# A change to a kernel

A Trainium2 kernel in raw Bass. Each change is traced through the code before it is run; then its result is given, and at the end why.

## The inputs

From the reference program:

~~~python
D_MODEL = 1024
BATCH = 1
SEQ = 256
DEPTH = 2
N_MIXERS = 2
PLE_DIM = 256
FFN_HIDDEN = ((8 * D_MODEL // 3 + 255) // 256) * 256
DA_HEADS = 8
DA_HEAD_DIM = D_MODEL // (2 * DA_HEADS)
Q_BLOCK = 128
NA_HEADS = 16
NA_HEAD_DIM = D_MODEL // NA_HEADS
GRID_W = 64
NA_KR = 8
NA_KC = 16
NORM_EPS = 1e-6
SUBLN_EPS = 1e-5
N_HEADS = 16
HEAD_DIM = D_MODEL // N_HEADS
HD = N_HEADS * HEAD_DIM
D_FF = ((8 * D_MODEL + 3 * 256 - 1) // (3 * 256)) * 256
BLOCK_Q = 128
N_A = DEPTH // 2
N_B = DEPTH - N_A
EPS = 1e-6
_drawn_inputs = setup_inputs
def setup_inputs(seed=0):
    out = dict(first_inputs(seed))
    for name, value in second_inputs(seed + 1).items():
        if name != "x":
            out[name + "_2"] = value
    return out
def setup_inputs(seed=0):
    import zlib
    import numpy as np
    out = dict(_drawn_inputs(seed))
    spreads = {}
    factors = {'norm_ple': 5.791,
     'da_lambda_k1': 8.0,
     'da_lambda_q2': 8.0,
     'na_b_qkv': 3.836,
     'attn_norm_g_2': 2.789,
     'shared_norm_g_2': 3.397,
     'shared_b_f_2': 5.372,
     'shared_k_norm_g_2': 8.0,
     'fox_q_norm_g_2': 8.0,
     'ple_norm_g_2': 8.0}
    for name, (base, spread) in spreads.items():
        noise = np.random.default_rng([zlib.crc32(name.encode()), seed]).standard_normal(out[name].shape)
        drawn = base * np.exp(spread * noise) if base else spread * noise
        out[name] = __import__('jax').numpy.asarray(drawn.astype(out[name].dtype))
    for name, factor in factors.items():
        out[name] = (out[name] * factor).astype(out[name].dtype)
    return out
~~~

## The kernel

This version passes the check below. Parts that the changes do not touch are left out, as marked.

~~~python
from contextlib import ExitStack
import math
import concourse.bass as bass
from concourse import mybir
F32 = mybir.dt.float32
F32R = mybir.dt.float32r
BF16 = mybir.dt.bfloat16
ALU = mybir.AluOpType
ACT = mybir.ActivationFunctionType
AX_X = mybir.AxisListType.X
P = 128
S = 256
T = S // P
D = 1024
KB = D // P
F = 2816
GC_COLS = 256
NG = F // GC_COLS
PD = 256
HG = 4
L_DA, L_NA, L_SB, L_FX = range(4)
LAYERS = 4
SCALE = 0.125
# ... lines 24 to 28 left out
RING = 6
# ... lines 30 to 40 left out
QK_UNITS, V_UNITS = KB // 2, KB // 4
GROUP_UNITS = QK_UNITS + V_UNITS
# ... lines 43 to 46 left out
U_FFN = U_GU0 + 4
U_DOWN_LAST = U_FFN + 6 * (NG - 1)
U_PROJ = U_DOWN_LAST + 2
U_GATE = U_PROJ + 2
UNITS = U_GATE + KB
G_WO, G_DOWN, G_GATE, GROUPS = 4, 5, 6, 7
def outs(b, L, g):
    if b < 2:
        return GROUPS * L + g
    return (GROUPS - HG // 2) * L + (g // 2 if g < G_WO else g - HG // 2)
def count(labels):
    return {x: n + 1 for n, x in enumerate(labels)}
PE_STEPS = {
    L_DA: [["evacqk"], ["turnqk"], ["scores0"], ["scores1"], [], ["turnp0"], ["pv0", "turnp1"], ["pv1*"], ["turno*"]],
    L_NA: [["evacqk"], ["turnqk"], ["scores0"], ["scores1"], [], ["turnp0"], ["turnp1"], ["pvt*"]],
    L_SB: [["evacqk"], ["turnqk"], ["scores0"], ["scores1"], [], ["turnp0"], ["turnp1"], ["pvt*"]],
    L_FX: [["evacqk"], [], ["turnqk0", "turnqk1/"], ["scores0"], ["scores1"], ["turnp0"], ["turnp1"], ["pvt*"]],
}
ACT_STEPS = {
    L_DA: [["evacqk"], ["turnqk"], [], ["exp0"], ["exp1"], ["turnp0"], ["pv0", "turnp1"], ["pv1*"], ["turno*"]],
    L_NA: [["evacqk"], ["turnqk"], [], ["exp0"], ["exp1"], ["turnp0"], ["turnp1"], ["pvt*"]],
    L_SB: [["evacqk"], ["turnqk"], [], ["exp0"], ["exp1"], ["turnp0"], ["turnp1"], ["pvt*"]],
# ... lines 69 to 79 stand in the diff
V_WAITS = {L_DA: {"pv0": 8, "pv1": 9, "turno": 10}, L_NA: {"pvt": 8}, L_SB: {"pvt": 8}, L_FX: {"pvt": 8}}
LAST_PV = 6
def last_steps(tables):
    place = "/" if tables is PE_STEPS else "+"
    return [["turnp1", "pv0", "pv1" + place], ["turno" + place], [], [], []]
def steps(tables, L, s, place="front"):
    found = []
    for j in (range(HG) if L == L_FX and s == GROUP_UNITS + QK_UNITS else range(HG)[::-1]):
# ... lines 88 to 102 left out
def keys(L, t):
    return P if L >= L_SB and t == 0 else S
def split_scores(L):
    return L < L_SB
def p_blocks(L, t):
    n = keys(L, t) // P
    if L == L_DA:
        return [(0, b, k) for b in range(2) for k in range(n)]
# ... lines 111 to 116 stand in the diff
def halves_at(r):
    return (2 * r, 2 * r + 1)
def turn_events():
    ev = []
    for L in range(LAYERS):
        for s in range(UNITS):
            for n, first in enumerate((0, U_GU0, U_GATE - 1)):
                if s in (first, first + 1) and (L, n) != (0, 0):
# ... lines 125 to 132 stand in the diff
                    ev += [("p", L, j, t, n) for n in range(len(p_blocks(L, t)) // 4)]
                elif name in ("pv0", "pv1"):
                    ev.append(("pv", L, j, int(name[-1])))
                elif name in ("turno", "pvt"):
                    ev.append(("o", L, j))
            if U_FFN <= s < U_DOWN_LAST and (s - U_FFN) % 6 == 1:
                ev += [("g", L, (s - U_FFN) // 6, t) for t in range(T)]
# ... lines 140 to 143 left out
EV = {x: n for n, x in enumerate(EV_LIST)}
SPLIT = count([x for x in EV_LIST if x[0] in ("x", "o", "g") or x[0] == "qk" and split_scores(x[1])])
NORMS = [(L, n) for L in range(2) for n in range(3)] + [(1, 3)] + [(L, n) for L in range(2, 4) for n in range(3)]
NORM = count(NORMS)
# ... lines 148 to 151 left out
GAIN_SHARED, GAIN_SUB, GAIN_K, GAIN_Q, GAIN_FINAL, GAIN_ROWS = 96, 104, 105, 106, 107, 115
# ... lines 153 to 175 left out
def build(nc, a, out):
    ctx = ExitStack()
    with ctx:
        def sb(name, shape, dt=F32):
            return ctx.enter_context(nc.sbuf_tensor(name, shape, dt))
        def ps(name, shape):
            return ctx.enter_context(nc.psum_tensor(name, shape, F32))
        def sem(name):
            return ctx.enter_context(nc.semaphore(name))
        raw = sb("raw", [P, RING, 1024])
        whi = sb("whi", [P, RING, 1024], F32R)
        wlo = sb("wlo", [P, RING, 1024], F32R)
        h = sb("h", [P, T, D])
        xhi = sb("xhi", [P, KB, S], F32R)
        xlo = sb("xlo", [P, KB, S], F32R)
# ... lines 191 to 194 left out
        qklo = split_qg
# ... lines 196 to 198 left out
        qkv = sb("qkv", [P, 2, T, 768])
        qkT = sb("qkT", [P, 4, S], F32R)
        z = sb("z", [P, T, 1024])
        aT = sb("aT", [P, T, 1024])
        bias = sb("bias", [P, T, HG, 1024])
        x_t = aT[:, :, :].rearrange("p t c -> p (t c)").rearrange("p (k s) -> p k s", s=S)
        o = sb("o", [P, T, 256])
        nab = sb("nab", [P, 2, 768])
        fin_gain = sb("fin_gain", [P, D])
# ... lines 208 to 216 stand in the diff
        mx = sb("mx", [P, T, 4])
        sums = sb("sums", [P, T, 4])
        rsum = sb("rsum", [P, T, 4])
        lamc = sb("lamc", [P, T, 2])
        ss_o = sb("ss_o", [P, T, 2])
        r_o = sb("r_o", [P, T, 2])
        ss_h = sb("ss_h", [P, T, 8])
# ... lines 224 to 229 stand in the diff
        wf = sb("wf", [P, KB, 16])
        wfg = sb("wfg", [P, KB, 16])
        wfhi = sb("wfhi", [P, KB, 16], F32R)
        wflo = sb("wflo", [P, KB, 16], F32R)
        bf = sb("bf", [P, 16])
# ... lines 235 to 242 left out
        rpb_dram = nc.dram_tensor("rpb_scratch", (120, 2, RPB_ROW), F32, kind="Internal").ap()
        nfc_dram = nc.dram_tensor("nfc_scratch", (16, S), F32, kind="Internal").ap()
        acc = [ps(f"acc{b}", [P, 512]) for b in range(4)]
        sc = ps("sc", [P, 2, 512])
        tb = [ps(f"turn{b}", [P, 512]) for b in range(2)]
        weights_in = [sem(f"weights_in{i}") for i in range(RING)]
        iota_ready, dist_ready = sem("iota_ready"), sem("dist_ready")
        part_in = [sem(f"part_in{i}") for i in range(4)]
        hi_done, lo_done, unit_done = sem("hi_done"), sem("lo_done"), sem("unit_done")
        acc_done = sem("acc_done")
        bank_out = [sem(f"bank_out{b}") for b in range(4)]
# ... lines 254 to 259 stand in the diff
        turn_out = [sem(f"turn_out{b}") for b in range(2)]
        x_in, nab_in = [sem(f"x_in{t}") for t in range(T)], [sem(f"nab_in{i}") for i in range(2)]
        x_t_in, x_t_hi, x_t_lo = [sem(f"x_t_in{n}") for n in range(len(X_PARTS))], sem("x_t_hi"), sem("x_t_lo")
        gains_in, side_in, misc_in = sem("gains_in"), sem("side_in"), sem("misc_in")
        side_hi, side_lo, lam_loaded = sem("side_hi"), sem("side_lo"), sem("lam_loaded")
        gains_ready = sem("gains_ready")
        consts, zero_ready = sem("consts"), sem("zero_ready")
        scaled_ready = sem("scaled_ready")
        ss_ready, rstd_ready, fin_ready = sem("ss_ready"), sem("rstd_ready"), sem("fin_ready")
        scores_done, z_ready, mx_ready, e_ready = (sem("scores_done"), sem("z_ready"), sem("mx_ready"),
                                                   sem("e_ready"))
        p_ready = sem("p_ready")
        a_ready, sp_ready, arg_ready = sem("a_ready"), sem("sp_ready"), sem("arg_ready")
        so_ready, ro_ready = sem("so_ready"), sem("ro_ready")
        rpb_load, rpb_store = sem("rpb_load"), sem("rpb_store")
        bias_ready, rpb_in = sem("bias_ready"), sem("rpb_in")
        sq_ready, sh_ready, rh_ready = sem("sq_ready"), sem("sh_ready"), sem("rh_ready")
        lam_dot, lam_exp = sem("lam_dot"), sem("lam_exp")
        wf_g, wf_hi, wf_ready = sem("wf_g"), sem("wf_hi"), sem("wf_ready")
        f_ready, f_sp, nfc_ready, nfc_store, nfc_load = (sem("f_ready"), sem("f_sp"), sem("nfc_ready"),
                                                         sem("nfc_store"), [sem(f"nfc_load{j}") for j in range(HG)])
        act_link, dve_link, pool_link = sem("act_link"), sem("dve_link"), sem("pool_link")
        out_stored = sem("out_stored")
        def acc_wait(eng, L, g, b, last):
            jobs = HG + HG // 2
            if g < HG:
                done, own = g + (g + b // 2) // 2 + 1, b % 2 == 0
            else:
                done, own = jobs + 3 * (g - HG) + b + 1, b < 3
            if own:
                eng.wait_ge(acc_done, (jobs + 3 * (GROUPS - HG)) * L + done)
            else:
                eng.wait_ge(unit_done, UNITS * L + last + 1)
        def wait_out(eng, e):
            eng.wait_ge(turn_out[e % 2], e // 2 + 1)
        def rs(L, n, t):
# ... lines 296 to 309 left out
        def _(sp):
# ... lines 311 to 333 left out
            def gu_parts(L, u, b, c0):
                gate, up, at = gate_up(L)
                dst = raw[:, u % RING, :].rearrange("p (k s c) -> p s k c", k=2, s=2)
                parts = []
                for sx, (w, off) in enumerate(((gate, 0), (up, at))):
                    src = w[2 * b * P:(2 * b + 2) * P, bass.ds(c0 + off, GC_COLS)]
                    parts.append((dst[:, sx], src.rearrange("(k p) c -> p k c", p=P), 1))
                return parts
            for L in range(LAYERS):
# ... lines 343 to 371 left out
                with sp.Fori(0, NG - 1) as i:
# ... lines 373 to 375 left out
                    for b in range(2):
                        u = base + U_FFN + 4 + b
                        src = down_w[L].rearrange("(g k p) c -> g k p c", k=2, p=P)[bass.ds(i, 1), b]
                        load(u, [(raw[:, u % RING, :], src.rearrange("g p c -> p (g c)"), 2)], i)
                def proj_parts(u, half):
                    dst = raw[:, u % RING, :].rearrange("p (k c) -> p k c", k=2)
# ... lines 382 to 398 left out
        def _(pool):
            links = [0]
            def link(ins):
                links[0] += 1
                ins.then_inc(pool_link, 1)
                pool.wait_ge(pool_link, links[0])
# ... lines 405 to 411 left out
            def alibi(j):
                pool.wait_ge(dist_ready, T)
                for blk in range(2):
                    slope = 2.0 ** -(2 * j + blk + 1)
                    for t in range(T):
                        for par in range(2):
                            at = par * 512 + blk * 256
                            last = pool.tensor_scalar(bias[:, t, j, at:at + S], dist[:, t, :], -slope, 1.0 / SCALE,
# ... lines 420 to 452 left out
            def load_nab(j):
                src = a["na_b_qkv"].rearrange("a (s c) -> a s c", s=3)[:, :, j * 256:j * 256 + 256]
# ... lines 455 to 477 left out
            def rpb_gather(t, r2, j):
                for par in range(2):
                    src = bass.AP(tensor=rpb_dram.tensor,
                                  offset=((4 * j + par) * 15 + 7 - 2 * t - r2) * RPB_ROW + 15 - 63,
                                  ap=[[1, 64], [2 * 15 * RPB_ROW, 2], [1, 256]])
                    dst = bias[64 * r2:64 * r2 + 64, t, j, par * 512:par * 512 + 512]
                    pool.dma_start(dst.rearrange("p (x c) -> p x c", x=2), src).then_inc(rpb_in, 16)
            def rpb_window(t, j):
                for par in range(2):
                    b = bias[:, t, j, par * 512:par * 512 + 512].rearrange("p (r c) -> p r c", c=64)
                    last = pool.tensor_tensor(b, b, window[:, ::-1].unsqueeze(1).to_broadcast([P, 8, 64]), ALU.add)
                return last
            alibi(0)
            for L in range(LAYERS):
# ... lines 492 to 497 stand in the diff
                    alibi(1)
                    alibi(2)
                if L == L_FX:
                    head_rms(0)
                    pool.wait_ge(nfc_store, 16)
                for s in range(U_GU0):
                    if L == L_NA and s < U_WO and s % GROUP_UNITS == 0:
                        j = s // GROUP_UNITS
                        if j >= 2:
                            pool.wait_ge(bank_out[3], outs(3, L, 2))
# ... lines 508 to 522 left out
                if L == L_DA:
                    pool.wait_ge(rpb_store, 16)
                    pool.wait_ge(z_ready, ATT[(L_DA, HG - 1, T - 1)])
                    pieces = [(t, j) for t in range(T) for j in range(HG)]
                    for n, (t, j) in enumerate(pieces):
# ... lines 528 to 531 left out
                        last = rpb_window(t, j)
# ... lines 533 to 537 left out
        def _(act):
            links = [0]
            def link(ins):
                links[0] += 1
                ins.then_inc(act_link, 1)
                act.wait_ge(act_link, links[0])
# ... lines 544 to 549 left out
            def split(u, parts, turns=0):
# ... lines 551 to 553 left out
                for c0, c1, g in parts:
                    scale = 1.0 if g is None else gain[:, g:g + 1]
                    ins = act.activation(whi[:, u % RING, c0:c1], raw[:, u % RING, c0:c1], ACT.Copy, scale=scale)
                ins.then_inc(hi_done, 1)
            def split_first(u):
                for k in range(2):
# ... lines 560 to 564 left out
                    act.activation(whi[:, u, 512 * k:512 * k + 512], raw[:, u, 512 * k:512 * k + 512], ACT.Copy,
                                   scale=gain[:, g:g + 1]).then_inc(hi_done, 1)
# ... lines 567 to 579 left out
            def turn_x(L, n, quarters):
                for q in quarters:
                    hf, t = halves(q)
                    e = EV[("x", L, n, q)]
                    act.wait_ge(turned, e + 1)
                    act.activation(xhi[:, 4 * hf:4 * hf + 4, t * P:(t + 1) * P],
                                   tb[e % 2][:, :].rearrange("p (k c) -> p k c", k=4), ACT.Copy).then_inc(turn_hi, 1)
            def attention(L, name, j):
                t = int(name[-1]) if name[-1] in "01" else 0
                B = j % 2
# ... lines 590 to 595 stand in the diff
                        for t in range(T):
                            acc_wait(act, L, j, t, GROUP_UNITS * j + QK_UNITS - 1)
                            act.activation(nab[:, t, 0:512], acc[t][:, :], ACT.Square).then_inc(sq_ready, 1)
                        return
                    act.wait_ge(rstd_ready, NORM[(L, 0)])
                    for t in range(T):
# ... lines 602 to 607 stand in the diff
                    for t in tiles_of(name):
                        e = EV[("qk", L, j, t)]
                        act.wait_ge(turned, e + 1)
                        src = tb[e % 2][:, :].rearrange("p (k c) -> p k c", k=4)
                        dst = qkT[:, :, t * P:(t + 1) * P]
                        if split_scores(L):
                            act.activation(dst, src, ACT.Copy).then_inc(turn_hi, 1)
                            continue
                        dst = qk32[:, :, t * P:(t + 1) * P]
                        if L == L_FX:
                            act.activation(dst[:, 0:2], src[:, 0:2], ACT.Copy, scale=gain[:, GAIN_Q:GAIN_Q + 1])
                            ins = act.activation(dst[:, 2:4], src[:, 2:4], ACT.Copy,
                                                 scale=gain[:, GAIN_K:GAIN_K + 1])
                        else:
                            ins = act.activation(dst, src, ACT.Copy)
                        ins.then_inc(turn_out[e % 2], 1)
                elif name.startswith("exp"):
                    if L == L_SB:
# ... lines 626 to 628 left out
                        act.activation(zt, zt, ACT.Sigmoid).then_inc(sp_ready, 1)
                    else:
# ... lines 631 to 634 left out
                        for x in range(4):
                            ins = act.activation(zt[:, x, :], zt[:, x, :], ACT.Exp, bias=mx[:, t, x:x + 1],
                                                 scale=-1.0, accum_out=sums[:, t, x:x + 1])
                        ins.then_inc(e_ready, 1)
                elif name.startswith("turnp"):
                    e = EV[("p", L, j, t, 0)]
                    act.wait_ge(turned, e + 1)
                    dst = aT[:, t, 0:512]
                    if kk == P:
                        dst = aT[:, t, :].rearrange("p (x k c) -> p x k c", k=2, c=P)[:, :, 0, :]
# ... lines 645 to 674 left out
            for L in range(LAYERS):
# ... lines 676 to 776 left out
                for q in range(4):
                    hf, t = halves(q)
                    acc_wait(act, L, G_GATE, q, UNITS - 1)
                    act.activation(aT[:, t, hf * 512:hf * 512 + 512], acc[q][:, :], ACT.Sigmoid,
                                   scale=rs(L, 2, t)).then_inc(gate_sig, 1)
# ... lines 782 to 784 left out
        def _(dve):
            links = [0]
            def link(ins):
                links[0] += 1
                ins.then_inc(dve_link, 1)
                dve.wait_ge(dve_link, links[0])
            def split(u, parts, turns=0):
                dve.wait_ge(hi_done, turns * 6 + splits(u))
                for c0, c1, g in parts:
                    w, hi, lo = (x[:, u % RING, c0:c1] for x in (raw, whi, wlo))
                    if g is None:
                        ins = dve.tensor_tensor(lo, w, hi.bitcast(F32), ALU.subtract)
                    else:
                        ins = dve.scalar_tensor_tensor(out=lo, in0=w, scalar=gain[:, g:g + 1],
                                                       in1=hi.bitcast(F32), op0=ALU.mult, op1=ALU.subtract)
                ins.then_inc(lo_done, 1)
            def split_first(u):
                for k in range(2):
                    g = GAIN_MIX[0] + 2 * u + k
                    split_x(2 * u + k)
                    w, hi, lo = (x[:, u, 512 * k:512 * k + 512] for x in (raw, whi, wlo))
# ... lines 806 to 828 left out
            def gated_side(L, quarters):
                for q in quarters:
# ... lines 831 to 834 left out
                    dve.tensor_tensor(aT[:, t, c], aT[:, t, c], z[:, t, c], ALU.mult).then_inc(gated, 1)
                    dve.wait_ge(gated, 4 * L + q + 1)
                    dve.tensor_tensor(h[:, t, c], h[:, t, c], aT[:, t, c], ALU.add).then_inc(bank_out[q], 1)
            def final_scaled():
                for q in range(4):
                    dve.wait_ge(bank_out[q], outs(q, 2, 0))
                for t in range(T):
                    dve.tensor_tensor(aT[:, t, :], h[:, t, :], fin_gain[:, :], ALU.mult).then_inc(scaled_ready, 1)
            def final_norm():
                dve.wait_ge(rstd_ready, NORM[(1, 3)])
                dve.wait_ge(turned, EV[("x", 2, 0, 3)] + 1)
                for t in range(T):
                    dve.scalar_tensor_tensor(out=h[:, t, :], in0=h[:, t, :], scalar=rs(1, 3, t),
                                             in1=fin_gain[:, :], op0=ALU.mult, op1=ALU.mult).then_inc(fin_ready, 1)
            def scores(L, j, t):
                kk = keys(L, t)
                zt = z[:, t, :].rearrange("p (x c) -> p x c", c=S)[:, :, 0:kk]
                src = sc[:, :, :].rearrange("p q (b c) -> p (q b) c", c=S)[:, :, 0:kk]
                if L == L_DA:
                    dve.wait_ge(bias_ready, j + 1)
                elif L in (L_NA, L_SB):
                    dve.wait_ge(bias_ready, HG + T)
                elif L == L_FX:
                    dve.wait_ge(bias_ready, HG + T + j + 1)
# ... lines 859 to 865 stand in the diff
                    add, to, prod = bias[:, t, j, x * S:x * S + kk], zt[:, x, :], src[:, x, :]
                    if L == L_NA:
                        add, to, prod = (y.rearrange("p (r c) -> p r c", c=64) for y in (add, to, prod))
                        add = add[:, :, ::-1]
                    ins = dve.tensor_tensor_reduce(out=to, in0=prod, in1=add, scale=-SCALE, scalar=3e38, op0=ALU.add,
                                                   op1=ALU.min, accum_out=mx[:, t, x:x + 1])
                ins.then_inc(z_ready, 1)
                if L == L_FX:
# ... lines 874 to 876 left out
                    dve.tensor_tensor(mx[:, t, :], mx[:, t, :], fq, ALU.subtract).then_inc(mx_ready, 1)
            def after_exp(L, j, t):
                kk = keys(L, t)
                if L == L_SB:
                    zt = z[:, t, :].rearrange("p (x c) -> p x c", c=S)[:, :, 0:kk]
# ... lines 882 to 893 left out
                if L == L_DA:
                    link(dve.tensor_scalar(lamc[:, t, :], rsum[:, t, 2:4], lam[:, 1:2], None, ALU.mult))
                    for b in range(2):
                        e0, e1 = (z[:, t, q * 512 + b * 256:q * 512 + b * 256 + 256] for q in range(2))
                        link(dve.tensor_scalar(e1, e1, lamc[:, t, b:b + 1], None, ALU.mult))
                        ins = dve.scalar_tensor_tensor(out=e0, in0=e0, scalar=rsum[:, t, b:b + 1], in1=e1,
                                                       op0=ALU.mult, op1=ALU.add)
                    ins.then_inc(a_ready, 1)
                    return
                zt = z[:, t, :].rearrange("p (x c) -> p x c", c=S)[:, :, 0:kk]
                dve.tensor_tensor(zt, zt, rsum[:, t, :].unsqueeze(2).to_broadcast([P, 4, kk]), ALU.mult)\
                    .then_inc(p_ready, 1)
# ... lines 906 to 912 stand in the diff
                    if half and j % 2 == 0:
                        return
                    if L == L_NA and not half:
                        dve.wait_ge(nab_in[B], 16 * (j // 2 + 1))
                        for t in range(T):
                            acc_wait(dve, L, j, t, GROUP_UNITS * j + QK_UNITS - 1)
                            dve.scalar_tensor_tensor(out=qkv[:, B, t, 0:512], in0=acc[t][:, :],
                                                     scalar=rs(L, 0, t), in1=nab[:, B, 0:512], op0=ALU.mult,
                                                     op1=ALU.add).then_inc(bank_out[t], 1)
                    elif half:
                        for t in range(T):
                            acc_wait(dve, L, j, 2 + t, GROUP_UNITS * (j + 1) - 1)
# ... lines 925 to 930 stand in the diff
                            else:
                                dve.tensor_scalar(dst, src, rs(L, 0, t), None, ALU.mult).then_inc(bank_out[2 + t], 1)
                    if L == L_FX and not half:
                        for t in range(T):
# ... lines 935 to 940 stand in the diff
                        lo_half(("qk", L, j, t), qklo[at], qkT[at],
                                tb[e % 2][:, :].rearrange("p (k c) -> p k c", k=4), e)
                elif name == "headnorm":
                    for t in range(T):
                        dve.wait_ge(rh_ready, 2 * j + t + 1)
                        dve.tensor_tensor(qkv[:, B, t, 0:512].rearrange("p (x c) -> p x c", c=64),
                                          acc[t][:, :].rearrange("p (x c) -> p x c", c=64),
                                          r_h[:, t, :].unsqueeze(2).to_broadcast([P, 8, 64]), ALU.mult)\
                            .then_inc(bank_out[t], 1)
                elif name == "mask":
                    dve.wait_ge(nfc_load[j], 16)
                    src = bias[:, 1, j, :].rearrange("p (x c) -> p x c", c=S)
                    dst = bias[:, 0, j, :].rearrange("p (x c) -> p x c", c=S)
                    m = incl[:, :].unsqueeze(1).to_broadcast([P, 4, P])
                    dve.tensor_tensor(dst[:, :, 0:P], src[:, :, 0:P], m, ALU.add)
                    dve.tensor_tensor(src[:, :, P:S], src[:, :, P:S], m, ALU.add).then_inc(bias_ready, 1)
# ... lines 957 to 962 left out
                elif name.startswith("turnp"):
                    if ("p", L, j, t, 1) in EV:
                        e = EV[("p", L, j, t, 1)]
                        dve.wait_ge(turned, e + 1)
                        dve.tensor_copy(aT[:, t, 512:1024], tb[e % 2][:, :]).then_inc(turn_out[e % 2], 1)
                elif name in ("pv0", "pv1"):
                    e = EV[("pv", L, j, t)]
                    dve.wait_ge(ro_ready, 2 * j + t + 1)
                    dve.tensor_tensor(o[:, t, :].rearrange("p (x c) -> p x c", x=2),
                                      tb[e % 2][:, 0:256].rearrange("p (x c) -> p x c", x=2),
                                      r_o[:, t, :].unsqueeze(2).to_broadcast([P, 2, P]), ALU.mult)\
                        .then_inc(turn_out[e % 2], 1)
                elif name in ("turno", "pvt"):
# ... lines 976 to 981 stand in the diff
                    dve.wait_ge(sig_done, turns * per + (wait_base + t + 1))
                    dve.scalar_tensor_tensor(out=sg, in0=banks[t][:, 256:512], scalar=rs(L, 1, t), in1=sg,
                                             op0=ALU.mult, op1=ALU.mult).then_inc(gmid, 1)
                for t in range(T):
                    sg = aT[:, 0, t * 256:t * 256 + 256]
# ... lines 987 to 1003 left out
            for L in range(LAYERS):
                base = UNITS * L
                for s in range(U_FFN):
# ... lines 1007 to 1012 left out
                    if s == U_GU0 + 1:
                        turn_x(L, 1, halves_at(1))
                    if s == 1 and L:
                        turn_x(L, 0, halves_at(1))
# ... lines 1017 to 1022 stand in the diff
                    if (L, s) == (2, U_GU0 - 2):
                        dve.wait_ge(fin_ready, T)
                    if L == L_FX and s == 2:
                        e = EV[("flog", L)]
                        dve.wait_ge(turned, e + 1)
                        dve.tensor_copy(fT, tb[e % 2][0:16, 0:S]).then_inc(turn_out[e % 2], 1)
                    if L == L_FX and s == 3:
                        e = EV[("flogB", L)]
                        dve.wait_ge(rstd_ready, NORM[(L, 0)])
                        dve.wait_ge(turned, e + 1)
                        bp = bf[:, :].rearrange("p (j b q) -> p q j b", q=2, b=2)
                        for t in range(T):
                            for q in range(2):
                                fd = f[:, t, :].rearrange("p (j q b) -> p q j b", q=2, b=2)[:, q]
                                fs = tb[e % 2][:, 16 * t:16 * t + 16].rearrange("p (j q b) -> p q j b", q=2, b=2)[:, q]
                                ins = dve.scalar_tensor_tensor(out=fd, in0=fs, scalar=rs(L, 0, t), in1=bp[:, q],
                                                               op0=ALU.mult, op1=ALU.add)
                        ins.then_inc(turn_out[e % 2], 1)
                    if L == L_FX and s == 5:
                        e = EV[("flogT", L)]
                        dve.wait_ge(turned, e + 1)
                        dve.tensor_copy(fT, tb[e % 2][0:16, 0:S]).then_inc(turn_out[e % 2], 1)
# ... lines 1045 to 1082 left out
                    if L == L_SB and s == 8:
                        dst = wfg[:, :, :].rearrange("p k (j q b) -> p q k j b", q=2, b=2)
                        src = wf[:, :, :].rearrange("p k (j b q) -> p q k j b", q=2, b=2)
                        gg = gain[:, GAIN_SHARED:GAIN_SHARED + KB].unsqueeze(2).unsqueeze(3).to_broadcast([P, KB, 4, 2])
                        for q in range(2):
                            ins = dve.tensor_tensor(dst[:, q], src[:, q], gg, ALU.mult)
# ... lines 1089 to 1137 left out
        def _(pe):
            def use(e, turns=0):
                if e >= 2:
                    pe.wait_ge(turn_out[e % 2], turns + e // 2)
# ... lines 1142 to 1147 left out
            def middle(L, s):
                for name, j in steps(PE_STEPS, L, s, "middle"):
                    attention(L, name, j)
            def wide_unit(L, s, kb, xh, xl, first, last, g, turns=0):
                u = UNITS * L + s
                ready(u, turns)
                for b in range(4):
                    half, t = halves(b)
# ... lines 1156 to 1165 left out
            def wide_last(L, s, kb, xh, xl, g, behind):
                ready(UNITS * L + s + 1)
                for b in range(4):
                    half, t = halves(b)
                    cols = slice(half * 512, half * 512 + 512)
                    for k in range(2):
# ... lines 1172 to 1174 left out
                        if b == 3:
                            ins.then_inc(unit_done, 1)
                        elif k == 1:
                            ins.then_inc(acc_done, 1)
                        behind(b, k)
            def x_wait(L, n, s, first, t):
                if (L, n) != (0, 0) and s in (first, first + 2):
                    wait_out(pe, EV[("x", L, n, (2 if s > first else 0) + t)])
            def first_pair(L, n, s, behind):
                wait_out(pe, EV[("x", L, n, 0)])
                for t in range(T):
                    if t:
                        wait_out(pe, EV[("x", L, n, t)])
                    if GROUPS * L and n == 0:
                        pe.wait_ge(bank_out[t], GROUPS * L)
                    for b in range(2):
# ... lines 1191 to 1193 left out
                        for k in range(2):
                            ins = three(acc[t][:, :], xhi[:, 2 * b + k, t * P:(t + 1) * P],
                                        xlo[:, 2 * b + k, t * P:(t + 1) * P], whi[:, u % RING, 512 * k:512 * k + 512],
                                        wlo[:, u % RING, 512 * k:512 * k + 512], b == 0 and k == 0, False)
                        if t == 1:
                            ins.then_inc(unit_done, 1)
                    if t == 0:
                        behind()
            def qkv_unit(L, s):
                u, j, b = UNITS * L + s, s // GROUP_UNITS, s % GROUP_UNITS
# ... lines 1204 to 1209 stand in the diff
                    bank = 2 * half + t
                    x_wait(L, 0, s, 0, t)
                    if first and outs(bank, L, j):
                        pe.wait_ge(bank_out[bank], outs(bank, L, j))
                    for k in range(2):
                        cols = slice(512 * k, 512 * k + 512)
                        if u < QK_UNITS and t == 0:
                            pe.wait_ge(x_t_lo, x_part(2 * u + k) + 1)
                        if u < 2 and t == 0:
                            pe.wait_ge(lo_done, 2 * u + k + 1)
                        ins = three(acc[bank][:, :], xhi[:, kb + k, t * P:(t + 1) * P],
                                    xlo[:, kb + k, t * P:(t + 1) * P], whi[:, u % RING, cols],
                                    wlo[:, u % RING, cols], first and k == 0, last and k == 1)
                    if last and t == 0:
# ... lines 1224 to 1229 stand in the diff
                ready(u, turns)
                for t in range(T):
                    dst = acc[t][:, :] if s < U_FFN else sc[:, t, :]
                    x_wait(L, 1, s, U_GU0, t)
                    if b == 0 and s >= U_FFN:
                        if isinstance(turns, int) and turns == 0:
                            pe.wait_ge(z_ready, ATT[(L, HG - 1, T - 1)])
# ... lines 1237 to 1245 left out
                ins.then_inc(unit_done, 1)
            def proj_unit(L, s, half):
# ... lines 1248 to 1262 left out
                ins.then_inc(unit_done, 1)
            def turn(e, blocks, width=P):
                for n, src in enumerate(blocks):
                    rows, cols = src.shape[0], src.shape[1]
                    ins = pe.transpose(tb[e % 2][0:cols, n * rows:(n + 1) * rows], src, ident[0:rows, 0:rows])
                ins.then_inc(turned, 1)
            def turn_x(L, n, quarters, h_ready):
                for q in quarters:
                    hf, t = halves(q)
                    e = EV[("x", L, n, q)]
                    use(e)
                    h_ready(q)
                    turn(e, [h[:, t, (4 * hf + k) * P:(4 * hf + k + 1) * P] for k in range(4)])
# ... lines 1276 to 1281 stand in the diff
                        use(e)
                        pe.wait_ge(bank_out[t], GROUPS * L + j + 1)
# ... lines 1284 to 1290 stand in the diff
                    if L and j == 0 and t == 0:
                        pe.wait_ge(proj_out, 4 * L)
                    kk = keys(L, t)
                    tile = slice(t * P, (t + 1) * P)
                    rows = [slice(64 * q, 64 * q + 64) for q in range(2)]
                    for b in range(2):
                        dst = [sc[:, q, b * S:b * S + kk] for q in range(2)]
# ... lines 1298 to 1307 left out
                elif name.startswith("turnp"):
# ... lines 1309 to 1312 left out
                    else:
                        pe.wait_ge(p_ready, SOFT[(L, j, t)] - SOFT[(L_DA, HG - 1, T - 1)])
# ... lines 1315 to 1372 left out
            for L in range(LAYERS):
                def h_start(q, L=L):
                    pe.wait_ge(bank_out[q], outs(q, L, 0))
                def h_ffn(q):
                    pe.wait_ge(bank_out[q], outs(q, L, G_WO + 1))
# ... lines 1378 to 1383 left out
                for s in range(U_FFN):
                    if L == L_FX and s in FORGET:
                        e = EV[(FORGET[s], L)]
                        use(e)
                        if FORGET[s] == "flog":
# ... lines 1389 to 1394 left out
                            ins.then_inc(turned, 1)
                        elif FORGET[s] == "flogB":
                            wait_out(pe, EV[("flog", L)])
                            turn(e, [fT[:, t * P:(t + 1) * P] for t in range(T)])
                        elif FORGET[s] == "flogT":
                            pe.wait_ge(f_ready, 1)
                            turn(e, [f2[:, t, :] for t in range(T)])
# ... lines 1402 to 1407 stand in the diff
                        first_pair(L, 0, s, lambda: turn_x(L, 0, halves_at(1), h_start))
                    elif s == U_GU0:
                        first_pair(L, 1, s, lambda: turn_x(L, 1, halves_at(1), h_ffn))
                    elif s == 1 and L or s in (U_GU0 + 1, U_WO + KB - 1):
                        pass
                    elif s < U_WO:
# ... lines 1414 to 1418 left out
                    elif s < U_GU0:
                        wait_out(pe, EV[("o", L, HG - 1)])
# ... lines 1421 to 1440 left out
                for b in range(2):
                    proj_unit(L, U_PROJ + b, b)
                    turn_x(L, 2, halves_at(b), lambda q: pe.wait_ge(bank_out[q], outs(q, L, G_DOWN + 1)))
# ... lines 1444 to 1453 left out
def layouts(inputs):
# ... lines 1455 to 1457 left out
    def qk_units(q, k):
        w = _np.stack([q, k]).reshape(2, QK_UNITS, 2, P, HG, 256)
        return w.transpose(4, 1, 3, 2, 0, 5).reshape(HG, QK_UNITS, P, 1024)
    rows = [inputs[n].reshape(-1, P) for n in ('norm_mix', 'norm_ffn', 'norm_ple', 'attn_norm_g_2', 'ffn_norm_g_2',
                                               'ple_norm_g_2', 'shared_norm_g_2', 'da_subln')]
    rows += [_np.tile(inputs[n].reshape(-1), 2)[None] for n in ('shared_k_norm_g_2', 'fox_q_norm_g_2')]
    rows.append(inputs['norm_final'].reshape(-1, P))
    qk = [inputs[n][0] for n in ('da_w_qkv', 'na_w_qkv', 'sb_w_qkv_2')]
    qk = [(w[:, 0:D], w[:, D:2 * D]) for w in qk] + [(inputs['fox_w_q_2'][0], inputs['shared_w_kvf_2'][:, 0:D])]
# ... lines 1467 to 1472 stand in the diff
    import concourse.bacc as _bacc
    from concourse import mybir as _mybir
    from concourse.bass_utils import run_bass_kernel_spmd as _run
    nc = _bacc.Bacc("TRN2", target_bir_lowering=False, num_devices=1)
    arrays, args = {}, {}
    laid_out = layouts({name: _np.asarray(x) for name, x in inputs.items()})
# ... lines 1479 to 1486 left out
~~~

## The check

Each version is built for the chip and then run in the instruction-level simulator with its race detector on. The run must end, and the outputs must be finite and agree with the reference within bounds. A version can fail by a data race, a semaphore race, a deadlock, NaN or inf, wrong values, a read of memory that it has not written, or a refusal by the build. The simulator fills memory that was never written with NaN and refuses most reads of bytes that still belong to an earlier tile.

## Change 1, to the kernel above

~~~diff
--- before.py
+++ after.py
@@ -69,11 +69,11 @@
     L_FX: [["evacqk"], [], ["turnqk0", "turnqk1+"], [], ["exp0", "exp1+"], ["turnp0"], ["turnp1"], ["pvt*"]],
 }
 DVE_STEPS = {
-    L_DA: [[], ["turnqk"], ["evacv", "scores0"], ["scores1"], ["post0"], ["post1"], ["pv0", "turnp1"], ["pv1*"],
+    L_DA: [["evacqk"], ["turnqk"], ["evacv", "scores0"], ["scores1"], ["post0"], ["post1"], ["pv0", "turnp1"], ["pv1*"],
            ["turno*"]],
     L_NA: [["evacqk"], ["turnqk"], ["evacv", "scores0"], ["scores1"], ["post0"], ["turnp0", "post1"], ["turnp1"],
            ["pvt*"]],
-    L_SB: [[], [], ["evacv", "scores0"], ["scores1"], ["post0", "post1"], ["turnp0"], ["turnp1"], ["pvt*"]],
+    L_SB: [["evacqk"], [], ["evacv", "scores0"], ["scores1"], ["post0", "post1"], ["turnp0"], ["turnp1"], ["pvt*"]],
     L_FX: [["evacqk"], ["headnorm"], ["evacv"], ["mask", "scores0"], ["scores1", "post0"], ["turnp0", "post1"], ["turnp1"],
            ["pvt*"]],
 }
@@ -111,6 +111,11 @@
     return [(q, b, k) for q in range(2) for b in range(2) for k in range(n)]
 def all_steps(L, s):
     return [x for place in ("front", "middle", "behind") for x in steps(PE_STEPS, L, s, place)]
+def across(L, j):
+    return L < L_FX and j > 0
+RS_SLOT = 6
+ACROSS = count([(L, j, b) for L in range(LAYERS) for j in range(HG) for b in range(2)
+                if across(L, j) and split_scores(L)])
 def tiles_of(name):
     return [int(name[-1])] if name[-1] in "01" else range(T)
 FORGET = {2: "flog", 3: "flogB", 5: "flogT", 6: "fcum"}
@@ -125,8 +130,10 @@
                     ev += [("x", L, n, q) for q in halves_at(s - first)]
             if L == L_FX and s in FORGET:
                 ev.append((FORGET[s], L))
+            if L < L_FX and s == RS_SLOT:
+                ev.append(("rs", L))
             for name, j in all_steps(L, s):
-                if name.startswith("turnqk"):
+                if name.startswith("turnqk") and not across(L, j):
                     ev += [("qk", L, j, t) for t in tiles_of(name)]
                 elif name.startswith("turnp"):
                     t = int(name[-1])
@@ -208,9 +215,11 @@
         qk32 = fin_gain[:, :].rearrange("p (k c) -> p k c", k=4)
         ident = sb("ident", [P, P])
         gain = sb("gain", [P, GAIN_ROWS])
-        junk = sb("junk", [P, D], BF16)
+        spare = sb("spare", [P, D // 2])
+        junk, rs_across = spare[:, :].bitcast(BF16), spare[:, 0:S]
         ss = sb("ss", [P, len(NORMS), T])
         v2 = sb("v2", [P, T])
+        rs_scale = sb("rs_scale", [P, T])
         rstd = sb("rstd", [P, len(NORMS), T])
         powm = sb("powm", [P, 8])
         eps_h = sb("eps_h", [P, T])
@@ -224,6 +233,7 @@
         r_h = sb("r_h", [P, T, 8])
         lam_in = sb("lam_in", [P, 4, 64])
         lam = sb("lam", [P, 4])
+        qk_bias = lam_in[:, 0, 0:4 * HG]
         strict = sb("strict", [P, S])
         incl = sb("incl", [P, P])
         window = sb("window", [P, 64])
@@ -254,6 +264,7 @@
         gu_done, gu_out = sem("gu_done"), sem("gu_out")
         sig_done, gmid = sem("sig_done"), sem("gmid")
         gated = sem("gated")
+        qk_hi, qk_lo, qk_bias_in = sem("qk_hi"), sem("qk_lo"), sem("qk_bias_in")
         proj_out, gate_sig = sem("proj_out"), sem("gate_sig")
         turned = sem("turned")
         turn_hi = sem("turn_hi")
@@ -492,6 +503,7 @@
                 if L == L_NA:
                     load_nab(0)
                     load_nab(1)
+                    pool.dma_start(qk_bias, a["qk_bias"]).then_inc(qk_bias_in, 16)
                 norm(L, 0)
                 load_side(L)
                 if L == L_DA:
@@ -590,6 +602,12 @@
                 kk = keys(L, t)
                 zt = z[:, t, :].rearrange("p (x c) -> p x c", c=S)[:, :, 0:kk]
                 if name == "evacqk":
+                    if across(L, j):
+                        if L == L_SB:
+                            acc_wait(act, L, j, 0, GROUP_UNITS * j + QK_UNITS - 1)
+                            act.activation(qk32[:, 0:2, :], acc[0][:, :].rearrange("p (c s) -> p c s", c=2), ACT.Copy)\
+                                .then_inc(bank_out[0], 1)
+                        return
                     if L == L_NA:
                         return
                     if L == L_FX:
@@ -602,6 +620,21 @@
                         acc_wait(act, L, j, t, GROUP_UNITS * j + QK_UNITS - 1)
                         act.activation(qkv[:, B, t, 0:512], acc[t][:, :], ACT.Copy, scale=rs(L, 0, t))\
                             .then_inc(bank_out[t], 1)
+                elif name.startswith("turnqk") and across(L, j):
+                    if L == L_SB:
+                        return
+                    if L == L_NA and j == 1:
+                        act.wait_ge(qk_bias_in, 16)
+                    for b in range(2):
+                        act.wait_ge(bank_out[b], GROUPS * L + j + 1)
+                        for c in range(2):
+                            n, src = 2 * b + c, qkv[:, B, b, c * S:(c + 1) * S]
+                            if L == L_NA:
+                                ins = act.activation(qkT[:, n, :], src, ACT.Identity,
+                                                     bias=qk_bias[:, 4 * j + n:4 * j + n + 1])
+                            else:
+                                ins = act.activation(qkT[:, n, :], src, ACT.Copy)
+                        ins.then_inc(qk_hi, 1)
                 elif name.startswith("turnqk"):
                     if L == 2 and j == 0:
                         act.wait_ge(fin_ready, T)
@@ -859,7 +892,8 @@
                 dve.wait_ge(scores_done, ATT[(L, j, t)])
                 if L == L_SB:
                     m = strict[:, S - kk:S] if t == 0 else strict[:, :]
-                    dve.scalar_tensor_tensor(out=zt, in0=src, scalar=SCALE, in1=m.unsqueeze(1).to_broadcast([P, 4, kk]),
+                    scale = rs_scale[:, t:t + 1] if across(L, j) else SCALE
+                    dve.scalar_tensor_tensor(out=zt, in0=src, scalar=scale, in1=m.unsqueeze(1).to_broadcast([P, 4, kk]),
                                              op0=ALU.mult, op1=ALU.add).then_inc(z_ready, 1)
                     return
                 for x in range(4):
@@ -906,7 +940,11 @@
             def attention(L, name, j):
                 t = int(name[-1]) if name[-1] in "01" else 0
                 B = j % 2
-                if name in ("evacqk", "evacv"):
+                if name == "evacqk" and across(L, j):
+                    qk_scaling(L, j)
+                elif name == "evacqk" and L in (L_DA, L_SB):
+                    return
+                elif name in ("evacqk", "evacv"):
                     if L != L_FX or name == "evacv":
                         dve.wait_ge(rstd_ready, NORM[(L, 0)])
                     half = name == "evacv"
@@ -925,6 +963,8 @@
                             dst = qkv[:, :, t, 512:768]
                             src = acc[2 + t][:, :].rearrange("p (x c) -> p x c", x=2)
                             if L == L_NA:
+                                for n in range(2):
+                                    dve.wait_ge(nab_in[n], 16 * (j // 2 + 1))
                                 dve.scalar_tensor_tensor(out=dst, in0=src, scalar=rs(L, 0, t),
                                                          in1=nab[:, :, 512:768], op0=ALU.mult,
                                                          op1=ALU.add).then_inc(bank_out[2 + t], 1)
@@ -935,6 +975,19 @@
                             dve.wait_ge(sq_ready, 2 * j + t + 1)
                             dve.tensor_reduce(ss_h[:, t, :], nab[:, t, 0:512].rearrange("p (x c) -> p x c", c=64),
                                               AX_X, ALU.add).then_inc(sh_ready, 1)
+                elif name == "turnqk" and across(L, j):
+                    for b in range(2):
+                        dve.wait_ge(qk_hi, ACROSS[(L, j, b)])
+                        for c in range(2):
+                            n, src = 2 * b + c, qkv[:, B, b, c * S:(c + 1) * S]
+                            hi = qkT[:, n, :].bitcast(F32)
+                            if L == L_NA:
+                                ins = dve.scalar_tensor_tensor(out=qklo[:, n, :], in0=src,
+                                                               scalar=qk_bias[:, 4 * j + n:4 * j + n + 1], in1=hi,
+                                                               op0=ALU.add, op1=ALU.subtract)
+                            else:
+                                ins = dve.tensor_tensor(qklo[:, n, :], src, hi, ALU.subtract)
+                        ins.then_inc(qk_lo, 1)
                 elif name == "turnqk":
                     for t in range(T):
                         e, at = EV[("qk", L, j, t)], (slice(None), slice(None), slice(t * P, (t + 1) * P))
@@ -976,6 +1029,12 @@
                     e = EV[("o", L, j)]
                     at = (slice(None), slice(2 * j, 2 * j + 2))
                     lo_half(("o", L, j), olo[at], ohi[at], tb[e % 2][:, :].rearrange("p (k c) -> p k c", k=2), e)
+            def qk_scaling(L, j):
+                for b in range(2) if split_scores(L) else [1]:
+                    acc_wait(dve, L, j, b, GROUP_UNITS * j + QK_UNITS - 1)
+                    dst = qkv[:, j % 2, b, 0:512].rearrange("p (c s) -> p c s", c=2) if split_scores(L) else qk32[:, 2:4, :]
+                    dve.tensor_tensor(dst, acc[b][:, :].rearrange("p (c s) -> p c s", c=2),
+                                      rs_across.unsqueeze(1).to_broadcast([P, 2, S]), ALU.mult).then_inc(bank_out[b], 1)
             def hidden(L, banks, wait_base, turns=0, per=0):
                 for t in range(T):
                     sg = aT[:, 0, t * 256:t * 256 + 256]
@@ -1017,6 +1076,12 @@
                     if (L, s) == (2, 1):
                         dve.wait_ge(misc_in, 16 * 3)
                         final_scaled()
+                    if L < L_FX and s == RS_SLOT:
+                        e = EV[("rs", L)]
+                        dve.wait_ge(turned, e + 1)
+                        link(dve.tensor_scalar(rs_scale[:, :], rstd[:, NORM[(L, 0)] - 1, :], SCALE, None, ALU.mult))
+                        dve.tensor_copy(rs_across, tb[e % 2][:, 0:S]).then_inc(turn_out[e % 2], 1)
+                        wait_out(dve, e)
                     if (L, s) == (2, 3):
                         dve.wait_ge(rstd_ready, NORM[(2, 0)])
                         final_norm()
@@ -1204,6 +1269,10 @@
                 if u > 1:
                     ready(u)
                 half = b >= QK_UNITS
+                if not half and across(L, j):
+                    across_unit(L, s, j, b)
+                    middle(L, s)
+                    return
                 kb = 2 * b if not half else 2 * (b - QK_UNITS) + V_UNITS * 2 * (j % 2)
                 first, last = kb == 0, kb == KB - 2
                 for t in range(T):
@@ -1224,6 +1293,22 @@
                         ins.then_inc(acc_done, 1)
                     if t == 0:
                         middle(L, s)
+                ins.then_inc(unit_done, 1)
+            def across_unit(L, s, j, b):
+                u, first, last = UNITS * L + s, b == 0, b == QK_UNITS - 1
+                for bank in range(2):
+                    if first:
+                        pe.wait_ge(bank_out[bank], outs(bank, L, j))
+                    for k in range(2):
+                        for c in range(2):
+                            w0, dst = 512 * k + 256 * bank + P * c, acc[bank][:, c * S:(c + 1) * S]
+                            wh, wl = whi[:, u % RING, w0:w0 + P], wlo[:, u % RING, w0:w0 + P]
+                            xh, xl = xhi[:, 2 * b + k, :], xlo[:, 2 * b + k, :]
+                            pe.matmul(dst, wh, xh, start=first and k == 0 and c == 0, stop=False)
+                            pe.matmul(dst, wl, xh, start=False, stop=False)
+                            ins = pe.matmul(dst, wh, xl, start=False, stop=last and k == 1 and c == 1)
+                    if last and bank == 0:
+                        ins.then_inc(acc_done, 1)
                 ins.then_inc(unit_done, 1)
             def gu_unit(L, s, b, turns=0):
                 u = UNITS * L + s
@@ -1276,6 +1361,8 @@
             def attention(L, name, j):
                 t = int(name[-1]) if name[-1] in "01" else 0
                 B = j % 2
+                if name.startswith("turnqk") and across(L, j):
+                    return
                 if name.startswith("turnqk"):
                     for t in tiles_of(name):
                         e = EV[("qk", L, j, t)]
@@ -1284,7 +1371,12 @@
                         turn(e, [qkv[:, B, t, k * P:(k + 1) * P] for k in range(4)])
                 elif name.startswith("scores"):
                     for tt in range(T):
-                        wait_out(pe, EV[("qk", L, j, tt)])
+                        if across(L, j) and split_scores(L):
+                            pe.wait_ge(qk_lo, ACROSS[(L, j, tt)])
+                        elif across(L, j):
+                            pe.wait_ge(bank_out[tt], GROUPS * L + j + 1)
+                        else:
+                            wait_out(pe, EV[("qk", L, j, tt)])
                     n = ATT[(L, j, t)] - 1
                     if n:
                         pe.wait_ge(z_ready, n)
@@ -1402,6 +1494,10 @@
                         else:
                             pe.wait_ge(nfc_ready, 1)
                             turn(e, [nfcT[:, t * P:(t + 1) * P] for t in range(T)])
+                    if L < L_FX and s == RS_SLOT:
+                        use(EV[("rs", L)])
+                        pe.wait_ge(rstd_ready, NORM[(L, 0)])
+                        turn(EV[("rs", L)], [rstd[:, NORM[(L, 0)] - 1, t:t + 1].to_broadcast([P, P]) for t in range(T)])
                     for name, j in steps(PE_STEPS, L, s):
                         attention(L, name, j)
                     if s == 0 and L:
@@ -1467,6 +1563,7 @@
     return {'x_t': transposed(inputs['x'][0]),
             'p_t': _np.stack([transposed(inputs[n][i, 0]) for n in ('p', 'p_2') for i in range(2)]),
             'gains': _np.concatenate(rows).T,
+            'qk_bias': inputs['na_b_qkv'].reshape(3, HG, 2, P)[0:2].transpose(3, 1, 0, 2).reshape(P, 4 * HG),
             'qk': _np.stack([qk_units(q, k) for q, k in qk])}
 def kernel(**inputs):
     import numpy as _np
~~~

### Trace

1. Hunks, in order.
 - `DVE_STEPS`: "evacqk" added as step 0 for L_DA and L_SB.
 - `across`, `RS_SLOT = 6`, `ACROSS`: new tables.
 - `turn_events`: one ("rs", L) event for L<3; "qk" events dropped for j>0 there.
 - Buffers: `junk` becomes a view of `spare`, sharing bytes with `rs_across`; `rs_scale` added; `qk_bias` views `lam_in`.
 - Semaphores `qk_hi`, `qk_lo`, `qk_bias_in`.
 - Pool: a DMA into `qk_bias`.
 - ACT: SB copy of acc[0] to qk32; hi half for DA and NA.
 - DVE: SB scale operand, `qk_scaling`, lo half, nab waits, the rs copy.
 - PE: `across_unit`, skipped transposes, new score waits, rs transposes.
 - `layouts`: `qk_bias`.

2. Shape of the new product. `across_unit` takes `w0 = 512*k + 256*bank + P*c`. `qk_units` transposes to (HG, unit, P, k, q-or-k, 256), so bank 0 is q, bank 1 is k, and c picks 128 of the 256 columns. Weights are stationary, `xhi[:, 2*b+k, :]` moves 256 columns, and the output is [128 features, 256 positions]. For j=1, b runs 0..3, so input blocks 0..7 are all covered. The terms are hi·hi, lo·hi and hi·lo, the three partial products wanted.

3. Does the second column half accumulate onto stale data? `start=first and k == 0 and c == 0` clears only once per bank. On the PSUM page of the Trainium skill, such a flag clears the bits of the whole 2 KiB bank on the written quadrants, and a later unflagged matmul overwrites where the bit is clear. The first c=1 matmul therefore overwrites columns 256..511. A flag at c=1 would have destroyed the c=0 sum; none is set.

4. Bank handshakes. For L=0, j=1 PE waits bank_out[0], bank_out[1] >= outs = 1, given by the j=0 evacuation. The last trip, b=3, increments acc_done once, on bank 0, and unit_done on bank 1. `acc_wait(dve, 0, 1, 0, 9)` gives acc_done >= 1+(1+0)//2+1 = 2: the q/k of j=0 gives 1 and that of j=1 gives 2, with the odd-j V job counted next. Bank 1 uses unit_done >= 10. Each bank gets one bank_out increment per j: both from DVE in DA and NA; in SB, bank 0 from ACT and bank 1 from DVE (`for b in range(2) if split_scores(L) else [1]`). Totals stay 7 per layer.

5. The j=0 path. DVE "evacqk" with DA or SB at j=0 reaches `elif name == "evacqk" and L in (L_DA, L_SB): return`; ACT still evacuates. NA at j=0 falls into the old branch. FX matches neither new branch. No bank is evacuated twice.

6. The rs event. In the event list rs comes after the x and FORGET events and before the steps of slot 6; PE emits it in that order at s=6. `use` waits for event e-2, and DVE gives exactly one turn_out. The source, `rstd[...].to_broadcast([P, P])`, is [128,128] with every column rstd, so each transpose yields rows equal to rstd over positions; the two fill tb columns 0..255. PE waits rstd_ready first, so DVE's read of rstd after `turned` is ordered. Can DVE read `rs_across` before its own copy lands? `wait_out(dve, e)` closes it: PE's `use` chain keeps a later event of that parity from supplying the count. `rs_scale` is closed by `link`.

7. Sharing of `rs_across` with `junk`. `rs_across` occupies bytes 0..1023 of 2048. It is written around s=6, after rstd_ready NORM[(L,0)]; for L=2 that count also covers the (1,3) norm, listed before (2,0). Last read is j=3 near s=22; the next norm needs the residual h written after the output projection, which follows DVE's scaling through PE. The writers of `junk` are in omitted lines; whether the DA sub-norm squares (`ss_o`) also use it is not visible. No printed line touches it between s=6 and s=22.

8. Hi and lo halves for DA and NA. `qk_scaling` writes qkv[:, B, b, 0:512]; ACT waits bank_out[b] >= 7L+j+1, writes qkT, and increments qk_hi after c=1. ACROSS runs 1..6 for DA, 7..12 for NA. DVE waits ACROSS[(L,j,b)], subtracts, and increments qk_lo; PE scores wait both b. Block n=2b+c matches the old four-block order. For NA, ACT computes src+bias and DVE (src+bias)-hi, with the same bias column 4j+n. `reshape(3,HG,2,P)[0:2].transpose(3,1,0,2)` gives that column order.

9. Reuse of qkv, qkT and qklo. At j=2 slot 0 was read by PE transposes of j=0, and DVE's j=0 lo halves followed `turned`. At j=3 slot 1 was read by ACT at j=1, and DVE waited the qk_hi that followed. Could ACT overwrite qkT while PE still scores j-1? ACT waits on bank_out, which follows the last q/k unit of j (s=9 for j=1). The scores of j=0 are issued earlier, and matmuls complete in order on the TensorE page. The old wait through `turned` has thus been replaced by an equal one.

10. SB. qk32 blocks 0:2 hold unscaled q, blocks 2:4 hold k times rstd by position. Scores are [query, key], so `rs_scale[:, t:t+1]` = rstd·0.125 restores the query factor; the mask is added afterwards. PE waits bank_out[0] and [1] >= 7·2+j+1, one for each half. At j=0 SCALE is still used. Overwrite of qk32 follows the acc waits, after the scores of j-1 as in step 9; the fin_gain alias was released at j=0 by fin_ready.

11. NA gains. The removed per-j wait nab_in[B] leaves evacv at odd j; the new loop waits both buffers at 16 for j=1, 32 for j=3. The j=2 reload waits bank_out[3] >= outs(3,1,2) = 6, given by evacv at j=1. No cycle forms.

12. `qk_bias` overlays lam_in. The DMA is issued in the NA turn of Pool, after Pool waited z_ready for the last DA tile, well past the lambda computation. ACT waits qk_bias_in at j=1, and DVE reads behind qk_hi. How `layouts` entries become arguments lies in omitted lines.

13. Deadlock. At s=10 in DA, DVE now waits for unit 9. PE's unit 9 needs earlier bank outputs and splits; NA already placed its evacuation at that slot. `middle` after `across_unit` is harmless, since the printed middle entries belong to FX and the last steps.

14. Operands. DVE reads one PSUM input per instruction (`acc[b]` with SBUF `rs_across`); ACT and DVE work on different banks. Space grows by only a few bytes.

15. Weighing. No fault follows from the printed lines. The riskiest new access is `rs_across` inside junk's bytes, fenced before by rstd_ready through PE and `wait_out(dve, e)`, and after by the residual chain. The unseen users of `junk` are the remaining doubt. The forecast is a pass.

Verdict before the run: it passes the check (chance of passing: 75 in 100).

### Result

The version passed the check. It also gave the right result on a Trainium2 chip.

## Why change 1 passed

A near version failed with a data race:

~~~text
RaceCondition: Single-core race (core 0)
READ(nab) without proper synchronization with prior op WRITE(nab) that updates nab_in0 to 32, but this READ only waited on nab_in0 >= 16. The prior op is SDMA packets on SWDGE queue 0 (qPoolDynamic) engines 0,1,2,3,4,5,6,7,8,9,10,11,12,13,14,15 (#39 on engine 0).
Prior Instruction I-965 :  PL DMACopy wait:S[bank_out3]>=6 out=[dt.float32@nab_set:[[1536, 128], [256, 3], [1, 256]]] in=[dt.float32@in_na_b_qkv_set+512:[[0, 128], [1024, 3], [1, 256]]] queue=qPoolDynamic mode=Copy oob_is_err=True cce_op=AluOpType.bypass single_packet=False ant_dge_precooked=False  update:S[nab_in0]+=16
[cut]
~~~

From that version to this one:

~~~diff
--- before.py
+++ after.py
@@ -964,4 +964,6 @@
                             src = acc[2 + t][:, :].rearrange("p (x c) -> p x c", x=2)
                             if L == L_NA:
+                                for n in range(2):
+                                    dve.wait_ge(nab_in[n], 16 * (j // 2 + 1))
                                 dve.scalar_tensor_tensor(out=dst, in0=src, scalar=rs(L, 0, t),
                                                          in1=nab[:, :, 512:768], op0=ALU.mult,
~~~

The change could most easily have broken at the NA bias rows in `nab`. Formerly every NA "evacqk" ran `dve.wait_ge(nab_in[B], 16 * (j // 2 + 1))`, which also ordered the later "evacv" read of `nab[:, :, 512:768]`. Now j>0 takes `qk_scaling(L, j)`, which waits on no nab semaphore. Only j=0 still waits, for nab_in[0] >= 16.

"evacv" runs its body at odd j, since `if half and j % 2 == 0: return`, and reads both `nab` buffers. The two added lines restore the order: at j=1 both counts must reach 16, at j=3 both must reach 32. Pool reloads after bank_out[3] >= 6, which the j=1 "evacv" supplies, so waiting for 32 closes no cycle.

The near version lacks exactly those lines. Its message names a load of `nab` gated by `S[bank_out3]>=6` that raises nab_in0 to 32, and a read that waited only for 16. That read is likely the j=3 "evacv", whose last nab_in0 wait was j=0's. By the code, nab_in[1] had no DVE wait there either (not run separately). The deciding rule, from the message, is that a read must be ordered after its own load, here by a wait for the count that load produces.

The trace in hindsight. The forecast was right. Step 11 decided it: it saw the lost wait, the two new waits at 16 and 32, and `outs(3,1,2)` = 5 + 1 = 6 given at j=1. The near run shows that this was a real risk. Recounted: acc_done 2 and unit_done 10 in step 4, ACROSS 1..6 and 7..12 in step 8, last q/k unit 9 in step 9 all hold. Step 15 ranked `rs_across` as the riskiest new access, while the near run broke at `nab`, the place that step 11 had cleared. Steps 9 and 13 place slots through `steps`, whose body is left out; step 7 rested on unseen users of `junk`, step 12 on unseen lambda and argument lines. The passing run reports no race there, which settles those doubts for the simulator; the chip run gave the right result.

To carry over. When a change gives a stage a new path that skips an old branch, list the DMA waits in that branch and check each later reader of the same buffer, at every reload, for a wait at that reload's count.
